# A change to a kernel

A Trainium2 kernel in raw Bass. Each change is traced through the code before it is run; then its result is given, and at the end why.

## The inputs

From the reference program:

~~~python
D_MODEL = 1024
BATCH = 1
SEQ = 512
DEPTH = 2
N_MIXERS = 2
N_GLA = (DEPTH + 1) // 2
N_POOL = DEPTH // 2
EPS = 1e-6
D_FF = 2816
GLA_HEADS = 4
GLA_KD = D_MODEL // 2
GLA_VD = D_MODEL
GLA_DK = GLA_KD // GLA_HEADS
GLA_DV = GLA_VD // GLA_HEADS
GATE_RANK = 16
GATE_TAU = 16.0
CHUNK = 64
POOL_WINDOWS = (2, 4, 8, 16)
POOL_GROUPS = len(POOL_WINDOWS)
POOL_GC = D_MODEL // POOL_GROUPS
MEM_LEN = 256
X_HEADS = 4
X_DH = D_MODEL // X_HEADS
kernel_name = "hybrid_gla_pool_macaron_memxattn"
_drawn_inputs = setup_inputs
def setup_inputs(seed: int = 0) -> dict:
    key = jax.random.key(seed)
    ks = iter(jax.random.split(key, 40))
    def nrm(shape, fan_in):
        return jax.random.normal(next(ks), shape, jnp.float32) * (fan_in ** -0.5)
    def gain(shape):
        return 1.0 + 0.02 * jax.random.normal(next(ks), shape, jnp.float32)
    def small(shape):
        return 0.01 * jax.random.normal(next(ks), shape, jnp.float32)
    D = D_MODEL
    return {
        "x": jax.random.normal(next(ks), (BATCH, SEQ, D), jnp.float32),
        "mem": jax.random.normal(next(ks), (BATCH, MEM_LEN, D), jnp.float32),
        "n_ffn1": gain((DEPTH, D)),
        "ffn1_w_gu": nrm((DEPTH, D, 2 * D_FF), D),
        "ffn1_w_down": nrm((DEPTH, D_FF, D), D_FF),
        "n_mix": gain((DEPTH, D)),
        "gla_w_in": nrm((N_GLA, D, 2 * GLA_KD + 2 * GLA_VD), D),
        "gla_w_g1": nrm((N_GLA, D, GATE_RANK), D),
        "gla_w_g2": nrm((N_GLA, GATE_RANK, GLA_KD), GATE_RANK),
        "gla_b_g": small((N_GLA, GLA_KD)),
        "gla_onorm": gain((N_GLA, GLA_DV)),
        "gla_w_out": nrm((N_GLA, GLA_VD, D), GLA_VD),
        "pool_w": nrm((N_POOL, POOL_GROUPS, POOL_GC, POOL_GC), POOL_GC),
        "pool_b": small((N_POOL, POOL_GROUPS, POOL_GC)),
        "pool_scale": gain((N_POOL, D)),
        "n_xattn": gain((DEPTH, D)),
        "n_mem": gain((DEPTH, D)),
        "x_w_q": nrm((DEPTH, D, D), D),
        "x_w_kv": nrm((DEPTH, D, 2 * D), D),
        "x_w_o": nrm((DEPTH, D, D), D),
        "n_ffn2": gain((DEPTH, D)),
        "ffn2_w_gu": nrm((DEPTH, D, 2 * D_FF), D),
        "ffn2_w_down": nrm((DEPTH, D_FF, D), D_FF),
        "n_final": gain((D,)),
    }
def setup_inputs(seed=0):
    import zlib
    import numpy as np
    out = dict(_drawn_inputs(seed))
    spreads = {}
    factors = {'n_ffn1': 4.032,
     'gla_b_g': 8.0,
     'gla_onorm': 5.109,
     'pool_b': 8.0,
     'pool_scale': 19.359,
     'n_xattn': 8.0,
     'n_mem': 8.0,
     'n_ffn2': 6.351,
     'n_final': 8.442}
    for name, (base, spread) in spreads.items():
        noise = np.random.default_rng([zlib.crc32(name.encode()), seed]).standard_normal(out[name].shape)
        drawn = base * np.exp(spread * noise) if base else spread * noise
        out[name] = __import__('jax').numpy.asarray(drawn.astype(out[name].dtype))
    for name, factor in factors.items():
        out[name] = (out[name] * factor).astype(out[name].dtype)
    return out
~~~

## The kernel

This version passes the check below. Parts that the changes do not touch are left out, as marked.

~~~python
from collections import namedtuple
from contextlib import ExitStack
import concourse.bass as bass
from concourse import mybir
F32 = mybir.dt.float32
F32R = mybir.dt.float32r
I32 = mybir.dt.int32
ALU = mybir.AluOpType
ACT = mybir.ActivationFunctionType
AX_X = mybir.AxisListType.X
P = 128
KB = 1024
def trunk(nc, io, out):
# ... lines 14 to 39 left out
    P1, P5, P6, P4, P2, P7, P3 = range(PRODUCTS)
# ... lines 41 to 78 left out
    def place_ffn(n):
        for part in range(RUNS[n]):
# ... lines 81 to 96 left out
            for pair in range(C // 2):
                for g, (_, rows) in enumerate(HALF_GROUPS):
                    place(("down", n, part, pair, g), 2, 2 if g == 1 else 0, rows)
# ... lines 100 to 164 left out
    def tile(i, q):
        return PER * DOWN_ORDER.index(i) + q
    def down_out(n, part):
        if n == 3:
            return OUTS
        return at[("tile", n, 0) if seven(n) else ("down", n, part, 0, 0)].out
# ... lines 171 to 184 left out
    with ctx:
# ... lines 186 to 204 left out
        raw = sb("raw", [P, 2, C, COLS])
# ... lines 206 to 259 left out
        S = region("S", 52 * KB, [P, 2, DV])
# ... lines 261 to 329 left out
        names = """first_cols_done identity_ready consts_ready mask_ready
                cols_done cols_ready
                w_hi_ready w_lo_ready part_done evacuated x_ready h_hi_ready h_ready sq_ready sq_added
# ... lines 333 to 339 left out
                mem_loaded mem_squared mem_root mem_rms_ready mem_scaled blocks_ready mem_stored m_hi_ready
# ... lines 341 to 350 left out
        sig = namedtuple("Semaphores", names)(*[sem(name) for name in names.split()])
# ... lines 352 to 425 left out
        def form_lo_count(m, i):
            return (sig.form_lo_ready, form_count(m, i)) if i != P3 else (sig.w_lo_ready, mixed_slots[m] + 1)
# ... lines 428 to 433 left out
        CHAIN_ADDED = {0: ((sig.x_stored_even, 0), (sig.x_stored_odd, 0), (sig.x_turned, 0)),
                       1: ((sig.mem_stored, 64 * MT), (sig.tok_loaded, 32), (sig.gain_loaded, 0)),
                       3: ((sig.t1_added, T1_OPENED + 16 * TRANSFERS), (sig.p_loaded_even, 128), (sig.p_loaded_odd, 128))}
        T3_ADDED = {0: ((sig.o_loaded, 0), (sig.p_loaded_even, 0), (sig.p_loaded_odd, 0)),
# ... lines 438 to 471 left out
        def half_columns(n, half):
            first = (half if n == 3 else 1 - half) * SEQ
            return slice(first, first + SEQ)
        def row_tokens(n, second):
            return slice(TH, SEQ) if second == (n == 3) else slice(0, TH)
        def rows_of(n, i, g):
            if (i, g) in RAW_AT:
                return wide(raw[:, raw_slot(n, RAW_AT[i, g])])[:, 0:DOWN_GROUPS[g][1], :]
            return w_rest[:]
        def down_source(n, k):
# ... lines 482 to 486 left out
            return rows_of(n, P3 if i == P7 else i, g)[:, at_q:at_q + nrows, :]
# ... lines 488 to 511 left out
        def _(sp):
# ... lines 513 to 516 left out
            def load(w, split_before, nrows, src):
                if split_before is not None:
                    sp.wait_ge(sig.w_lo_ready, split_before)
# ... lines 520 to 527 left out
            def load_wide(name, weight, half, first_col):
                w = at[name].slot
                sp.wait_ge(sig.w_lo_ready, w - 1)
# ... lines 531 to 533 left out
            def load_down_products(n):
                down = (io.ffn1_w_down, io.ffn2_w_down)[n % 2][n // 2].rearrange("(k p) n -> p k n", p=P)
                w0 = first_tile(n)
                def load_rows(i, g):
# ... lines 538 to 540 left out
                    sp.dma_start(rows_of(n, i, g), down[:, first:first + nrows, half_columns(n, int(i == P3))])\
                      .then_inc(done, 16)
                def load_chain(g):
                    k0, nrows = DOWN_GROUPS[g]
                    sp.dma_start(w_chain[:, k0:k0 + nrows, :], down[:, k0:k0 + nrows, half_columns(n, 0)])\
                      .then_inc(CHAIN_LOADED[n][g][0], 16)
                sp.wait_ge(sig.w_lo_ready, w0 - 1)
                load_rows(P1, 0)
                sp.wait_ge(sig.w_lo_ready, w0)
# ... lines 550 to 552 left out
                sp.wait_ge(sig.w_lo_ready, w0 + tile(P1, 1) + 1)
# ... lines 554 to 556 left out
                sp.wait_ge(sig.w_lo_ready, w0 + tile(P1, 3) + 1)
# ... lines 558 to 560 left out
                for g in range(3):
                    sp.wait_ge(sig.w_lo_ready, w0 + tile(P2, min(2 * g + 1, PER - 1)) + 1)
# ... lines 563 to 571 left out
            def load_ffn(n):
                layer = n // 2
                gu, down = ((io.ffn1_w_gu, io.ffn1_w_down), (io.ffn2_w_gu, io.ffn2_w_down))[n % 2]
# ... lines 575 to 582 left out
                for part in range(RUNS[n]):
                    for s in run_slots(n, part):
# ... lines 585 to 587 left out
                        if w in mixed_slots and by_transfer(mixed_slots.index(w)):
                            load_outer(mixed_slots.index(w), both, s)
                            sp.wait_ge(sig.w_lo_ready, w - 1)
# ... lines 591 to 595 left out
                        if s < 2 and n > 0 and AFTER_SEVEN.get(FEEDS[n]) == n - 1:
                            sp.wait_ge(sig.w_lo_ready, first_tile(n - 1) + tile(P7, 2 * s + 1) + 1)
                        else:
                            sp.wait_ge(sig.w_lo_ready, w - 1)
# ... lines 600 to 605 left out
                    for pair in range(C // 2):
                        for g, (row, nrows) in enumerate(HALF_GROUPS):
                            load_fixed(("down", n, part, pair, g), down[layer], part * HALF + row, nrows, pair * COLS)
# ... lines 609 to 652 left out
        def _(pool):
# ... lines 654 to 699 left out
            def add_squares(f, ms=None):
                for m in ms or range(C):
# ... lines 702 to 708 left out
                    else:
                        pool.wait_ge(sig.sq_added, C * (f - 1) + m)
                        nc.gpsimd.tensor_tensor(acc[:], acc[:], sq[:, m % 2, :], ALU.add).then_inc(sig.sq_added, 1)
# ... lines 712 to 721 left out
                    pool.dma_start(p_raw(h)[:, mt, :].rearrange("p (t s) -> p t s", t=T),
                                   p_scratch[n].rearrange("t (a p) s -> a p t s", a=MT)[mt]).then_inc(p_all_loaded(n)[0], 16)
            def turn_x():
                to = x_scratch.rearrange("(b i) f -> i b f", i=32)
                for m in range(C):
                    if m + 2 < mixed_count(3, 0):
                        add_outer(3, 0, m + 2)
                    pool.wait_ge(sig.x_blocks_ready, C // 2 + m + 1)
                    for a in range(4):
                        f0 = m * P + 32 * a
                        pool.dma_start(to[:, :, f0:f0 + 32],
                                       x_blocks[32 * a:32 * (a + 1), m % 4, :].rearrange("i (b j) -> i b j", j=32))\
                            .then_inc((sig.x_stored_even, sig.x_stored_odd)[m // 2 % 2], 16)
                for l in range(C + 2, mixed_count(3, 0)):
                    add_outer(3, 0, l)
                    if l in X_BACK:
                        half, pair = divmod(X_BACK.index(l), 2)
                        pool.wait_ge(sig.x_stored_even, 48 + (C + 4) * 2 * 16)
                        pool.wait_ge(sig.x_stored_odd, 48 + (C + 4) * 2 * 16)
                        hs, tokens_of = slice(half * SEQ, (half + 1) * SEQ), slice(2 * pair, 2 * pair + 2)
                        pool.dma_start(x_by_token[:, tokens_of, hs],
                                       x_scratch.rearrange("(t p) f -> p t f", p=P)[:, tokens_of, hs])\
                            .then_inc(sig.x_turned, 16)
            def store_o(h):
                n = TURNED.index(h)
                pool.wait_ge(sig.o_blocks_ready, n + 1)
                to = o_scratch[n].rearrange("t (b i) s -> i (t b) s", i=32)
                for a in range(4):
                    pool.dma_start(to[:, :, 32 * a:32 * (a + 1)],
                                   p_blocks[32 * a:32 * (a + 1), :].rearrange("i (b j) -> i b j", j=32))\
                        .then_inc(sig.p_stored, 16)
            def load_o(h):
                n = TURNED.index(h)
                pool.wait_ge(sig.p_stored, 64 * (n + 1))
                for c in range(2):
                    pool.dma_start(u[:, c, :].rearrange("p (t s) -> p t s", t=T),
                                   o_scratch[n].rearrange("t (c p) s -> c p t s", c=2)[c]).then_inc(sig.o_loaded, 16)
            def memory_store():
                columns_of = mem_scratch.rearrange("(b i) t -> i b t", i=32)
                for mt in range(MT):
                    pool.wait_ge(sig.blocks_ready, mt + 1)
                    for a in range(4):
                        tokens_of = slice(mt * P + 32 * a, mt * P + 32 * (a + 1))
                        pool.dma_start(columns_of[:, :, tokens_of],
                                       mem_blocks[32 * a:32 * (a + 1), mt, :].rearrange("i (b j) -> i b j", j=32))\
                            .then_inc(sig.mem_stored, 16)
            def add_outer(n, part, l):
                m, s = mixed_first[n, part] + l, l + first_mixed(n, part)
                before, sums = 16 * transfers_before(m), outer_sums[l % 2]
                up = (io.ffn1_w_gu, io.ffn2_w_gu)[n % 2][n // 2].rearrange("(k p) (g n) -> p k g n", p=P, g=2)[:, :, 1, :]
                pool.wait_ge(sig.t1_loaded, OPENED + before + 16)
                pool.wait_ge(sig.t1_added, T1_OPENED + before)
                pool.dma_start(sums[:, 0], up[:, 0:KH, s * P:(s + 1) * P], accum_op=ALU.add).then_inc(sig.t1_added, 16)
                pool.wait_ge(sig.t3_loaded, before + 16)
                pool.wait_ge(sig.t3_added, T3_OPENED + before)
                pool.dma_start(sums[:, 1], up[:, KH:, s * P:(s + 1) * P], accum_op=ALU.add).then_inc(sig.t3_added, 16)
            def add_run(n, part):
                for l in range(2, mixed_count(n, part)):
                    add_outer(n, part, l)
            def add_down_sums(n):
                down = (io.ffn1_w_down, io.ffn2_w_down)[n % 2][n // 2].rearrange("(k p) n -> p k n", p=P)
                w0 = first_tile(n)
                def add_chain(g, first, half):
                    k0, nrows = DOWN_GROUPS[g]
                    pool.dma_start(w_chain[:, k0:k0 + nrows, :], down[:, first + k0:first + k0 + nrows, half_columns(n, half)],
                                   accum_op=ALU.add).then_inc(CHAIN_ADDED[n][g][0], 16)
                pool.wait_ge(sig.product_done, PRODUCTS_DONE[n])
                pool.wait_ge(sig.form_lo_ready, FORMS_DONE[n])
                for g in range(3):
                    pool.wait_ge(CHAIN_LOADED[n][g][0], CHAIN_LOADED[n][g][1] + 16)
                    if g == 2:
                        pool.wait_ge(sig.w_lo_ready, w0 + tile(P1, 2 * g + 1) + 1)
                    add_chain(g, 0, 1)
                if n == 3:
                    pool.dma_start(final_gain[:], io.n_final.unsqueeze(0).broadcast_to([P, D])).then_inc(sig.gain_loaded, 16)
                for g in range(3):
                    pool.wait_ge(sig.w_lo_ready, w0 + tile(P5, 2 * g + 1) + 1)
                    pool.wait_ge(CHAIN_ADDED[n][g][0], CHAIN_ADDED[n][g][1] + 16)
                    add_chain(g, HALF, 1)
                def add_fourth(g):
# ... lines 802 to 808 stand in the diff
                        .then_inc(T3_ADDED[n][g][0], 16)
                add_fourth(0)
                add_fourth(1)
                add_third(0)
                add_third(1)
                add_third(2)
                add_fourth(2)
            row = 0
            pool.wait_ge(sig.h_ready, C)
            for vec in rows:
                pool.dma_start(vec_rows[row:row + vec.shape[0], :], vec).then_inc(vec_loaded, 16)
                row += vec.shape[0]
            pool.dma_start(g1[:], io.gla_w_g1[0].rearrange("(k p) r -> p k r", p=P)).then_inc(gates_loaded, 16)
            for part in range(6):
                pool.dma_start(g2[part * RANK:(part + 1) * RANK, :], io.gla_w_g2[0]).then_inc(gates_loaded, 16)
            add_run(0, 0)
            add_down_sums(0)
            pool.wait_ge(sig.form_lo_ready, FORMS_DONE[0] + tile(P7, PER))
            pool.dma_start(mem_tok[:], io.mem[0].rearrange("(t p) d -> p t d", p=P)).then_inc(sig.mem_loaded, 16)
            pool.wait_ge(sig.norm_summed, 1)
            nc.gpsimd.memset(scan_mask[:], 1.0).then_inc(sig.scanmask_ready, 1)
            pool.wait_ge(sig.scanmask_ready, 1)
            nc.gpsimd.memset(scan_mask[:].rearrange("p (n c) -> p n c", c=P)[:, :, 0:1], 0.0)\
              .then_inc(sig.scanmask_ready, 1)
            nc.gpsimd.memset(acc[:], 0.0).then_inc(sig.at_zeroed, 1)
            pool.wait_ge(sig.norm_ready, RMS_FEEDS.index(1) + 1)
            pool.dma_start(rms_scratch.rearrange("t p -> (t p)").unsqueeze(0), rms[0:1, :]).then_inc(sig.tok_loaded, 16)
            pool.wait_ge(sig.tok_loaded, 16)
            pool.dma_start(rms_tok[:], rms_scratch.rearrange("t p -> p t"), allow_slow_non_contiguous=True)\
                .then_inc(sig.tok_loaded, 16)
            memory_store()
            store_o(0)
            load_o(0)
            store_o(2)
            pool.wait_ge(sig.mem_stored, MT * 4 * 16)
            pool.wait_ge(sig.qin_ready, HEADS)
            pool.wait_ge(sig.decay_ready, HEADS)
            pool.dma_start(mem_cols[0][:], mem_scratch.rearrange("(c p) t -> p c t", p=P)).then_inc(sig.mem_loaded, 16)
            load_o(2)
            add_squares(2)
            for h in range(HEADS):
                turn_p(0, h)
            add_squares(3)
            add_run(1, 0)
            add_down_sums(1)
            pool.dma_start(mem_cols[1][:], mem_scratch.rearrange("(c p) t -> p c t", p=P)).then_inc(sig.mem_loaded, 16)
            add_run(2, 0)
            add_run(2, 1)
            bands()
            add_squares(5, range(6))
            store_x(4)
            store_x(5)
            load_x_turned(0, sig.x_turned)
            add_squares(5, (6,))
            store_x(6)
            add_squares(5, (7,))
            store_x(7)
            load_x_turned(1, sig.gain_loaded)
            add_squares(6)
            for h in range(2):
                turn_p(1, h)
            add_squares(7)
            turn_x()
            add_down_sums(3)
        @block.tensor
        def _(pe):
            def chunk_bank(o):
                if o >= 4:
                    pe.wait_ge(sig.evacuated, o - 3)
                return o % 4
            def weights(s, kk, c):
                cs = slice(c * P, (c + 1) * P)
                return w_hi[:, s, kk, cs], w_lo[:, s, kk, cs]
            def project(name, right, nrows=C, k0=0, feed=None, n=SEQ, middle=None, new=None, within=None):
                w = at[name].slot
                pe.wait_ge(sig.w_lo_ready, w + 1)
                if feed is not None:
                    banks = [chunk_bank(at[name].out + c) for c in range(2)]
                    for kk in range(nrows):
                        pe.wait_ge(sig.h_ready, H_BASE[feed] + kk + 1)
# ... lines 889 to 908 left out
            def project_wide(name, outs, half, left, tiles):
                w = at[name].slot
                pe.wait_ge(sig.w_lo_ready, w + 1)
# ... lines 912 to 946 left out
            def down_ready(n, k):
                i, last_slot = DOWN_ORDER[k // PER], mixed_end(n, 0) - 1
                pe.wait_ge(sig.form_lo_ready, FORMS_DONE[n] + k + 1)
                pe.wait_ge(sig.w_lo_ready, first_tile(n) + k + 1)
# ... lines 951 to 1016 left out
            def first_project():
# ... lines 1018 to 1027 left out
                for kk in range(C):
                    pe.wait_ge(sig.h_ready, kk + 1)
                    if kk in FIRST:
# ... lines 1031 to 1033 left out
                        else:
                            pe.wait_ge(sig.w_lo_ready, 1)
# ... lines 1036 to 1042 left out
            def second_project():
                name = ("gu", 0, 1)
                for c in range(2):
                    bank = at[name].out + c
                    for kk in range(C):
                        if c == 0 and kk == 0:
                            pe.wait_ge(sig.first_w_lo, PIECES)
                        if c == 0 and kk == C // 2:
                            pe.wait_ge(sig.w_lo_ready, 2)
# ... lines 1052 to 1077 left out
            def mixed_slot(n, part, l, j=None):
# ... lines 1079 to 1107 left out
                pe.wait_ge(sig.w_lo_ready, count(1, mixed_slots[m] + 1))
# ... lines 1109 to 1115 left out
            def half_down(n, part):
                w0, o0 = at["down", n, part, 0, 0].slot, at["down", n, part, 0, 0].out
                end = mixed_end(n, part)
                with pe.Fori(0, 2) as i:
                    for pair in range(2):
                        if pair == 1:
                            pe.wait_ge(sig.mixed_dve_step, dve_step(end - 1, C21_TAKEN))
                        for g, (k0, nrows) in enumerate(HALF_GROUPS):
                            s = 2 * pair + g
                            pe.wait_ge(sig.w_lo_ready, w0 + s + 1 + 4 * i)
                            pe.wait_ge(sig.mid_ready, FC * n + HALF * part + k0 + nrows)
                            for c in range(2):
# ... lines 1128 to 1132 left out
                                for kk in range(nrows):
                                    last = three_products(ps[:, o % 4, :], weights(area[w0 + s], kk, c),
# ... lines 1135 to 1284 left out
            def first_cross_out(i):
                name = ("xo", i, 0)
                w = at[name].slot
                pe.wait_ge(sig.w_lo_ready, w + 1)
# ... lines 1289 to 1302 left out
            def project_cross_out(i, pair):
                name = ("xo", i, pair)
                w = at[name].slot
                pe.wait_ge(sig.w_lo_ready, w + 1)
# ... lines 1307 to 1330 left out
            def project_pool():
                w = at["pool"].slot
                pe.wait_ge(sig.w_lo_ready, w + 1)
# ... lines 1334 to 1408 left out
        def _(act):
# ... lines 1410 to 1521 left out
                        form_hi(m, P4, sig.product_done, product_count(m, P4))
                        high_silu(m - 1, s - 1)
                    if following:
                        form_hi(m + 1, P2, sig.product_done, product_count(m, P2))
                    elif seven(n):
                        down_form_hi(n, 0)
                        down_hi(n, 0)
                    act.wait_ge(sig.mixed_dve_step, dve_step(m, C11_TAKEN))
                    nc.scalar.activation(t[:, s % 2, 0:TH], t[:, s % 2, 0:TH], ACT.Silu).then_inc(sig.mixed_act_step, 1)
                    if l > 0:
                        half_mid_hi(m - 1, s - 1)
                    elif part == 0:
                        plain_mid_hi(s - 1)
                    if following:
                        form_hi(m + 1, P7, sig.product_done, product_count(m, P7))
                if seven(n):
                    down_form_hi(n, 1)
                    down_hi(n, 1)
                    for k in (2, 3):
                        down_form_hi(n, k)
                    down_hi(n, 2)
                    high_silu(m, s)
                    return
                split_hi((w + 1) % 2, area[w + 1], loaded[w + 1], product_count(m, P3), slot_rows[w + 1],
                         sig.product_done)
                high_silu(m, s)
                half_mid_hi(m, s)
            def opening():
                split_next(at["gu", 0, 0].slot)
                first_square(3)
                first_root()
                x_sums_hi(0, 0)
                scale_x(0, 1)
                load_silu()
                for c in range(2):
                    act.wait_ge(sig.evacuated, at["gu", 0, 0].out + c + 1)
                    nc.scalar.activation(t[:, c, :], t[:, c, :], ACT.Silu).then_inc(sig.silu_done, 1)
                x_sums_hi(0, 1)
                scale_x(0, 2)
                split_next(at["gu", 0, 1].slot)
                x_sums_hi(0, 2)
                scale_x(0, 3)
                x_sums_hi(0, 3)
                split_next(at["gu", 0, 2].slot)
            def ffn(n, between=None):
                if n == 0:
                    opening()
                else:
                    if FEEDS[n] not in AFTER_SEVEN:
                        norm_root(FEEDS[n])
                        x_sums_hi(FEEDS[n], 3)
                    split_next(at["gu", n, 0].slot)
                    load_silu()
                for part in range(RUNS[n]):
                    mixed_run(n, part)
                    if part == 1 and between is not None:
                        between()
                    if seven(n):
                        down_products(n)
                        continue
                    f = FEED_AFTER[n]
                    for pair in range(C // 2):
                        split_next(at["down", n, part, pair, 0].slot)
                        w = at["down", n, part, pair, 1].slot
                        if part == 1:
                            feed(f, 2 * pair)
                            feed(f, 2 * pair + 1)
                            split_next(w)
                        elif pair < 3:
                            split_next(w)
                        if (n, part, pair) == (2, 1, 1):
                            band_split()
            def down_hi(n, k):
                i, q = DOWN_ORDER[k // PER], k % PER
                g, last_slot = q // 2, mixed_end(n, 0) - 1
                if (i, g) in RAW_AT:
                    r = RAW_AT[i, g]
                    act.wait_ge(raw_loaded[raw_slot(n, r)], raw_count(n, r))
                elif i == P1:
                    act.wait_ge(CHAIN_LOADED[n][2][0], CHAIN_LOADED[n][2][1] + 16)
# ... lines 1602 to 1608 stand in the diff
                    act.wait_ge(sig.product_done, (product_count(last_slot, P5), product_count(last_slot, P2),
                                                   product_count(last_slot, P3), PRODUCTS_DONE[n])[k])
                else:
                    act.wait_ge(sig.part_done, down_part(n) + 2 * (k - 3))
                hi_part(down_w(n, w_hi, k), down_source(n, k)).then_inc(sig.w_hi_ready, 1)
            def down_form_hi(n, k):
                i, q = DOWN_ORDER[k // PER], k % PER
                last_slot, last_row = mixed_end(n, 0) - 1, sum(DOWN_TILES[q]) - 1
                row_sums, before = ROW_SUMS[n]
                if i in (P1, P2):
                    act.wait_ge(*row_ready(n, last_row + (HALF if i == P2 else 0)))
                elif i in (P5, P4):
                    act.wait_ge(sig.mixed_dve_step, dve_step(last_slot, GATED))
                    act.wait_ge(row_sums, before + HALF)
                else:
                    act.wait_ge(row_sums, before + HALF + PER * (P6, P3, P7).index(i) + q + 1)
                in_ring = k - extra_forms(n)
                if in_ring < 0 and n == 3:
                    act.wait_ge(sig.x_turned, 48 + 16 + 64)
                elif 0 <= in_ring < 8:
                    act.wait_ge(sig.product_done, product_count(last_slot, (P5, P6, P7, P3)[in_ring // 2]))
                elif in_ring >= 8:
                    act.wait_ge(sig.part_done, down_part(n) + 2 * (k - 7 + 2 - extra_forms(n)))
                hi_part(down_forms(n, first_hi_forms, s_hi, k), down_form_source(n, k)).then_inc(sig.form_hi_ready, 1)
            def down_products(n):
                down_hi(n, 3)
                for k in range(LAST_TILE):
                    if k == 12 and n == 3:
                        nc.scalar.activation(idle[:], eps[:], ACT.Sqrt)
                    if k >= 4:
                        down_hi(n, k)
                    if k + 4 < LAST_TILE:
                        down_form_hi(n, k + 4)
                    if n < 3:
                        if k == 4 and n == 0:
                            gates_split()
                        if k == 12:
                            nc.scalar.activation(idle[:], eps[:], ACT.Sqrt)
                        if k == LAST_TILE - 2:
                            if n == 1:
                                scale_x(FEED_AFTER[n], 0)
                                scale_x(FEED_AFTER[n], 1)
                            feed_square(FEED_AFTER[n], 0)
                        continue
                    if k == 18:
                        for tt in (0, 1):
                            token_squares(early(tt), tt, evacuated_after(3, P2) - 1 + tt)
                    if k in (34, 35):
                        tt = k - 34
                        token_squares(1 - early(tt), tt, evacuated_after(3, P3) - 1 + tt)
                        token_root(tt)
                    if k in (37, 38):
                        token_out(k - 37)
                if n == 3:
                    for tt in (2, 3):
                        token_squares(early(tt), tt, evacuated_after(3, P7) - 5 + tt)
                if n < 3:
                    feed_after_products(n)
            def feed_after_products(n):
                f, w = FEED_AFTER[n], first_tile(n) + LAST_TILE
                for m in range(1, KH):
                    feed_square(f, m)
                act.wait_ge(sig.w_lo_ready, w)
                for m in range(KH):
                    act.wait_ge(*x_final(f, m))
                    feed_hi(f, m)
                if n == 1:
                    scale_x(f, 2)
                split_hi(w % 2, area[w], loaded[w], slot_end[w - 3], C)
                if n == 1:
                    scale_x(f, 3)
                for m in range(KH, C):
                    act.wait_ge(*x_final(f, m))
                    feed_hi(f, m)
                for m in range(KH, C):
                    feed_square(f, m)
                if n == 0:
                    sums_hi(f)
                split_hi((w + 1) % 2, area[w + 1], loaded[w + 1], slot_end[w - 1], C)
                norm_root(f)
# ... lines 1689 to 1830 left out
            def memory_root():
                act.wait_ge(sig.mem_loaded, 16)
# ... lines 1833 to 1843 left out
            def memory(i):
                act.wait_ge(sig.mem_loaded, 16 * (i + 2))
# ... lines 1846 to 2107 left out
        def _(dve):
# ... lines 2109 to 2112 left out
            def split_lo(s, to, hi_count, nrows):
                dve.wait_ge(sig.w_hi_ready, hi_count)
                lo_part(w_lo[:, to, 0:nrows, :], raw[:, s, 0:nrows, :], w_hi[:, to, 0:nrows, :])\
                    .then_inc(sig.w_lo_ready, 1)
# ... lines 2117 to 2123 left out
            def form_lo(m, i):
                w = mixed_slots[m]
                dve.wait_ge(*form_hi_count(m + int(i == P4), i))
                lo_part(form(w_lo, w, i), form_source(w, i), form(w_hi, w, i))\
                    .then_inc(sig.w_lo_ready if i == P3 else sig.form_lo_ready, 1)
            def sum_columns(m):
# ... lines 2130 to 2135 left out
                nc.vector.tensor_tensor(outer_sums[in_run[m] % 2][:], *outer_columns(w), ALU.add)\
                  .then_inc(sig.w_sum_ready, 1)
            def sum_three(m):
# ... lines 2139 to 2141 left out
                nc.vector.tensor_tensor(inner_sums[:, 0], quarter(mixed_slots[m], 1, 1), outer_sums[in_run[m] % 2][:, 0],
                                        ALU.add).then_inc(sig.w_sum_ready, 1)
            def sum_four(m):
# ... lines 2145 to 2150 left out
                nc.vector.tensor_tensor(inner_sums[:, 1], quarter(mixed_slots[m], 1, 0), inner_sums[:, 0], ALU.add)\
                  .then_inc(sig.w_sum_ready, 1)
            def sum_x(f, kk):
# ... lines 2154 to 2166 left out
                nc.vector.scalar_tensor_tensor(x_sums[:, 3, :], x[:, kk + KH, low], gain(f, kk + KH), x_sums[:, 1, :],
                                               ALU.mult, ALU.add).then_inc(sig.x_sum_step, 1)
# ... lines 2169 to 2184 left out
            def sum_x_last(f, kk):
                low, sums = slice(0, TH), x_sums_early[:, kk]
                dve.wait_ge(sig.x_sum_step, OPENED + 4 * KH * FEEDS.index(f) + 12)
                nc.vector.scalar_tensor_tensor(sums[:, 3, :], x[:, kk + KH, low], gain(f, kk + KH), sums[:, 1, :],
                                               ALU.mult, ALU.add).then_inc(sig.x_sum_step, 1)
# ... lines 2190 to 2212 left out
            def mixed_run(n, part):
# ... lines 2214 to 2262 left out
                def high_gated(m, s):
                    dve.wait_ge(sig.silu_done, FC * n + s + 1)
                    dve.wait_ge(sig.mixed_dve_step, dve_step(m, C22_READY))
                    if seven(n):
                        gated(mid[:, s, TH:], t[:, s % 2, TH:], sq[:, s % 2, 0:TH], s).then_inc(sig.mixed_dve_step, 1)
                        if n == 3 and s >= HALF:
                            dve.wait_ge(sig.mixed_dve_step, dve_step(m, GATED))
                            nc.vector.tensor_tensor(mid[:, s - HALF, TH:], mid[:, s - HALF, TH:], mid[:, s, TH:], ALU.add)\
# ... lines 2271 to 2274 left out
                def mid_scaled(s):
# ... lines 2276 to 2280 left out
                    if s >= HALF:
                        second = row_tokens(n, True)
                        dve.wait_ge(sig.mid_ready, FC * n + s + 1)
                        nc.vector.tensor_tensor(mid[:, s - HALF, second], mid[:, s - HALF, second], mid[:, s, second],
                                                ALU.add).then_inc(ROW_SUMS[n][0], 1)
# ... lines 2286 to 2381 left out
            def window_counts():
                nc.vector.memset(inv_count[:, 0, :], 1.0).then_inc(sig.counts_ready, 1)
                dve.wait_ge(sig.counts_ready, 1)
                nc.vector.tensor_tensor_scan(inv_count[:, 3, :], inv_count[:, 0, :], inv_count[:, 0, :], 0.0, ALU.mult,
                                             ALU.add).then_inc(sig.counts_ready, 1)
# ... lines 2387 to 2421 left out
            def ffn(n, between=None):
# ... lines 2423 to 2430 left out
                for part in range(RUNS[n]):
# ... lines 2432 to 2434 left out
                    def residual(m):
                        name = ("down", n, part, m // 2, 1)
# ... lines 2437 to 2443 left out
                        nc.vector.tensor_tensor(x[:, m, :], x[:, m, :], t[:, c, :], ALU.add)\
# ... lines 2445 to 2451 left out
                    for pair in range(C // 2):
# ... lines 2453 to 2456 left out
                        split_next(at["down", n, part, pair, 0].slot)
                        w = at["down", n, part, pair, 1].slot
# ... lines 2459 to 2510 left out
            def down_lo(n, k):
                dve.wait_ge(sig.w_hi_ready, first_tile(n) + k + 1)
                lo_part(down_w(n, w_lo, k), down_source(n, k), down_w(n, w_hi, k)).then_inc(sig.w_lo_ready, 1)
# ... lines 2514 to 2543 left out
            def take_product(n, i, tokens_of=range(T)):
                dve.wait_ge(sig.evacuated, evacuated_after(n, i) - len(POSTS[i]))
                for tt, half, sign in POSTS[i]:
# ... lines 2547 to 2549 left out
                    if n < 3:
# ... lines 2551 to 2553 left out
                        nc.vector.scalar_tensor_tensor(now, ps[:, bank, :].rearrange("p (c n) -> p c n", c=2), 0.5 * sign, now,
                                                       ALU.mult, ALU.add).then_inc(sig.evacuated, 1)
# ... lines 2556 to 2559 left out
                    nc.vector.scalar_tensor_tensor(now, ps[:, bank, :], (rms_tok if sign > 0 else rms_neg)[:, tt:tt + 1], now,
                                                   ALU.mult, ALU.add).then_inc(sig.evacuated, 1)
# ... lines 2562 to 2658 left out
            def add_square(f, m):
                dve.wait_ge(sig.sq_ready, C * (f - 1) + m + 1)
                if m == 1:
# ... lines 2662 to 2664 left out
                    nc.vector.tensor_tensor(acc[:], square_of(f, 0), square_of(f, 1), ALU.add).then_inc(sig.sq_added, 2)
                    return
                dve.wait_ge(sig.sq_added, C * (f - 1) + m)
                nc.vector.tensor_tensor(acc[:], acc[:], square_of(f, m), ALU.add).then_inc(sig.sq_added, 1)
            def plain_residual(name, f, m):
                bank = part(name, m % 2)
                nc.vector.tensor_tensor(x[:, m, :], ps[:, bank, :], x[:, m, :], ALU.add).then_inc(sig.evacuated, 1)
# ... lines 2672 to 2679 left out
            def gates_sum(pair):
# ... lines 2681 to 2686 left out
                for c in range(2):
                    nc.vector.tensor_tensor_scan(b[:, 2 * pair + c, :], scan_mask[:], ln[:, c, :], 0.0, ALU.mult, ALU.add)\
# ... lines 2689 to 2742 left out
            def states(h):
# ... lines 2744 to 2746 left out
                for n in range(T - 1):
# ... lines 2748 to 2753 left out
                    else:
                        dve.wait_ge(sig.s_ready, 3 * h + n)
                        nc.vector.scalar_tensor_tensor(S[:, n % 2, :], S[:, (n - 1) % 2, :], decay[:, n:n + 1], update,
                                                       ALU.mult, ALU.add).then_inc(sig.s_ready, 1)
# ... lines 2758 to 2947 left out
            def windows(g):
# ... lines 2949 to 2956 left out
                for n, step in enumerate(steps):
# ... lines 2958 to 2960 left out
                    nc.vector.tensor_tensor(dst[:, :, PAD:], src[:, :, PAD:], src[:, :, PAD - step:PAD + SEQ - step],
                                            ALU.add).then_inc(sig.window_ready, 1)
# ... lines 2963 to 2997 left out
            def pool_output(m):
                dve.wait_ge(sig.evacuated, at["pool"].out + m + 1)
                nc.vector.tensor_tensor(x[:, m, :], x[:, m, :], t[:, m % 2, :], ALU.add).then_inc(sig.x_ready, 1)
# ... lines 3001 to 3015 left out
            for m in range(C):
                if m in FIRST:
# ... lines 3018 to 3023 left out
                    lo_part(w_lo[:, 0, rows_now, :], raw[:, 0, rows_now, :], w_hi[:, 0, rows_now, :])\
                        .then_inc(sig.first_w_lo if r < PIECES - 1 else sig.w_lo_ready, 1)
# ... lines 3026 to 3033 left out
            lo_part(w_lo[:, 1, C // 2:, :], raw[:, 1, C // 2:, :], w_hi[:, 1, C // 2:, :]).then_inc(sig.w_lo_ready, 1)
# ... lines 3035 to 3169 left out
def kernel(**inputs):
# ... lines 3171 to 3175 left out
    for name, value in inputs.items():
        array = np.ascontiguousarray(value)
        arrays[f"in_{name}"] = array
        io[name] = nc.dram_tensor(f"in_{name}", array.shape, mybir.dt.from_np(array.dtype), kind="ExternalInput").ap()
# ... lines 3180 to 3184 left out
~~~

## The check

Each version is built for the chip and then run in the instruction-level simulator with its race detector on. The run must end, and the outputs must be finite and agree with the reference within bounds. A version can fail by a data race, a semaphore race, a deadlock, NaN or inf, wrong values, a read of memory that it has not written, or a refusal by the build. The simulator fills memory that was never written with NaN and refuses most reads of bytes that still belong to an earlier tile.

## Change 1, to the kernel above

~~~diff
--- before.py
+++ after.py
@@ -802,7 +802,15 @@
                     pool.wait_ge(sig.w_lo_ready, w0 + tile(P6, 2 * g + 1) + 1)
                     pool.wait_ge(CHAIN_ADDED[n][g][0], CHAIN_ADDED[n][g][1] + 32)
                     add_chain(g, HALF, 0)
+                def add_third_rows(q):
+                    pool.wait_ge(sig.w_lo_ready, w0 + tile(P3, q) + 1)
+                    pool.dma_start(rows_of(n, P3, 0)[:, 2 * q:2 * q + 2, :], down[:, 2 * q:2 * q + 2, half_columns(n, 1)],
+                                   accum_op=ALU.add).then_inc((T3_ADDED[n][0][0], sig.mem_loaded)[q], 16)
                 def add_third(g):
+                    if (n, g) == (3, 0):
+                        add_third_rows(0)
+                        add_third_rows(1)
+                        return
                     k0, nrows = DOWN_GROUPS[g]
                     pool.wait_ge(sig.w_lo_ready, w0 + tile(P3, 2 * g + 1) + 1)
                     pool.dma_start(rows_of(n, P3, g), down[:, k0:k0 + nrows, half_columns(n, 1)], accum_op=ALU.add)\
@@ -1602,7 +1610,10 @@
                 elif i in (P2, P3):
                     act.wait_ge(REST_LOADED[n][0], REST_LOADED[n][1] + (16 if i == P2 else 32))
                 elif i == P7:
-                    act.wait_ge(T3_ADDED[n][g][0], T3_ADDED[n][g][1] + 16)
+                    if (n, q) == (3, 1):
+                        act.wait_ge(sig.mem_loaded, 16 + 16)
+                    else:
+                        act.wait_ge(T3_ADDED[n][g][0], T3_ADDED[n][g][1] + 16)
                 else:
                     act.wait_ge(CHAIN_ADDED[n][g][0], CHAIN_ADDED[n][g][1] + 16 * ((P5, P6, P4).index(i) + 1))
                 if k < 4:
~~~

### Trace

**Step 1. The hunks.**
- Hunk 1a adds `add_third_rows(q)`. It waits on `sig.w_lo_ready`, then issues an accumulate DMA into `rows_of(n, P3, 0)[:, 2q:2q+2, :]`. It increments `T3_ADDED[n][0][0]` for q=0 and `sig.mem_loaded` for q=1, by 16 each.
- Hunk 1b: for (n, g) == (3, 0), `add_third` makes two such calls in place of one DMA over the group.
- Hunk 2: in `down_hi`, product P7, for (n, q) == (3, 1), ACT waits `sig.mem_loaded >= 16 + 16` in place of the `T3_ADDED` wait. All other P7 tiles keep the old wait.

**Step 2. Do the two pieces cover the old rows, and is the operand legal?**
The old DMA moved `DOWN_GROUPS[0]`, rows k0 to k0+nrows. With D_FF = 2816 there are 22 row blocks of 128, so HALF is 11. `g = q // 2` maps tiles 0 and 1 to group 0. The definitions of `DOWN_GROUPS` and `DOWN_TILES` are left out; groups of 4, 4 and 3 rows with two-row tiles fit HALF = 11 and the two tiles per group. On that reading q=0 covers rows 0:2 and q=1 covers rows 2:4. Source and destination carry the same row slice, and the column half is unchanged. The DMA is issued from GpSimd with `accum_op`, and the Trainium skill's DMA page ties accumulation to SWDGE (GpSimd), so the engine is legal. The two destinations are disjoint, so the hazard between overlapping accumulates does not arise between them.

**Step 3. Can the early start of a piece overwrite bytes that P3 still reads?**
For q=0 the wait is `w0 + tile(P3, 0) + 1`. `down_lo` waits on `w_hi_ready`, reads `down_source(n, k)`, then increments `w_lo_ready`. That count therefore covers both the hi read and the lo read of P3 tile 0, which are rows 0:2. For q=1 the wait is `tile(P3, 1) + 1`, which is the same bound as the old `2*g+1` with g=0. The write-after-read side closes on these waits.

**Step 4. What value does `mem_loaded` hold when n=3 begins?**
The printed increments on the pool queue, in order:
- `mem_tok` load after `add_down_sums(0)`: 0 to 16.
- `mem_cols[0]` load before `load_o(2)`: 16 to 32.
- `mem_cols[1]` load after `add_down_sums(1)`: 32 to 48.

The ACT waits agree: `memory_root` waits 16, and `memory(i)` waits `16 * (i + 2)`, which is 32 for i=0 and 48 for i=1. So ACT has itself seen 48 in the second layer's memory work, before the last FFN. The new DMA takes the semaphore from 48 to 64.

**Step 5. What does the new wait require?**
`act.wait_ge(sig.mem_loaded, 16 + 16)` asks for 32. That was reached when `mem_cols[0]` landed, in layer 0. The completion of `add_third_rows(1)` is value 64. No printed line clears `mem_loaded`. The wait is therefore met on arrival and says nothing about the new DMA.

**Step 6. Does something else order ACT's read after that DMA?**
The read is `hi_part(down_w(n, w_hi, k), down_source(n, k))` with i = P7, q = 1. `down_source` maps P7 to `rows_of(n, P3, g)`, so it reads the rows that the q=1 DMA rewrites. Candidates:
- The preceding tile (P7, q=0) waits `T3_ADDED[3][0]` at base + 16. For n=3 that increment now comes from the q=0 DMA alone. The q=1 DMA is issued after it, so that count says nothing about the later one. Even on one queue an earlier DMA's completion would not order the later one's data; by the Trainium skill's "DMA: Bandwidth & Descriptors", the DMA's own full semaphore count shows that its data has landed.
- The `part_done` wait, `down_part(n) + 2 * (k - 3)`, counts matmul work that frees the w_hi slot. PE's `down_ready` waits on `form_lo_ready` and `w_lo_ready`. Neither comes from the q=1 DMA.
- (P7, q=2) waits on the group 1 semaphore, but that comes later in ACT's stream.
- DVE's `down_lo` for this tile waits only on `w_hi_ready`, which comes from ACT's own read. It inherits the same gap.

No printed wait names 64 on `mem_loaded`.

**Step 7. Is the DMA really able to overlap the read?**
Pool runs `add_fourth(0)`, `add_fourth(1)`, then `add_third(0)`, with waits on `w_lo_ready` before the third-product pieces. ACT at P7 tile 1 has passed P3 tile 1 and its PE waits. The DMA may have landed in a typical timing if several tiles of matmul work lie between. That is distance, not order. The accumulate reads and later writes its bytes, with no bound from ACT's side. If the ACT read came first, it would take raw P3 rows without the added half and P7 would be wrong. In either timing the DMA write and the ACT read (and DVE's) of those rows are unordered.

**Step 8. Is the semaphore itself raced?**
`mem_loaded` goes 48 to 64 by one DMA. The wait for 48 in `memory(1)` precedes the n=3 work: P3 tile 1's `w_lo_ready` count depends on ACT having issued that tile's hi part, after `memory(1)`. So the new increment cannot help to meet an old wait. The new wait at 32 was met long before, so no rival increment is involved. For q=0, `T3_ADDED[3][0]` still gets one increment of 16, so any later count on it stays whole. No wait is left unmet, so no hang follows.

**Step 9. Weighing.**
Coverage, legality, write-after-read and counts close. The fault is the threshold: 32 where the new DMA's completion is 64. ACT's read of rows 2:4 for (P7, 1) at n=3, and DVE's lo read behind it, have nothing ordering them after the accumulate DMA. The missing order exists on every schedule, so a race detector should meet it first; wrong values are only possible, by timing. The forecast is a data race on the P3/P7 row buffer.

Verdict before the run: it fails with a data race (chance of passing: 4 in 100).

### Result

The version failed with a data race.

~~~text
RaceCondition: Single-core race (core 0)
READ(raw) without proper synchronization with prior op WRITE(raw) that updates mem_loaded to 64, but this READ only waited on mem_loaded >= 48. The prior op is SDMA packets on SWDGE queue 0 (qPoolDynamic) engines 0,1,2,3,4,5,6,7,8,9,10,11,12,13,14,15 (#294 on engine 0).
Prior Instruction I-1776 :  PL DMACopy wait:S[w_lo_ready]>=267 out=[dt.float32@raw_set+3072:[[4096, 128], [512, 2], [1, 512]]] in=[dt.float32@in_ffn2_w_down_set+3146240:[[1024, 128], [131072, 2], [1, 512]]] queue=qPoolDynamic mode=Copy oob_is_err=True cce_op=AluOpType.add single_packet=False ant_dge_precooked=False  update:S[mem_loaded]+=16
Current Instruction I-14881 : ACT Activation wait:S[part_done]>=432 out=[dt.float32r@w_hi_set+1024:[[4096, 128], [1, 1024]]] in=[dt.float32@raw_set+3072:[[4096, 128], [1, 1024]], 0, 1, 0] func=ActivationFunctionType.Copy  update:S[w_hi_ready]++1
~~~

## Trying a fix

Steps 5 and 6 found this fault. I-1776, the q=1 accumulate, raises `mem_loaded` from 48 to 64; I-14881 reads the same `raw` bytes at 3072 with only 48 known. Its threshold, `16 + 16`, must be 64, the full count; the semaphore can stay.

~~~diff
--- before.py
+++ after.py
@@ -1612,5 +1612,5 @@
                 elif i == P7:
                     if (n, q) == (3, 1):
-                        act.wait_ge(sig.mem_loaded, 16 + 16)
+                        act.wait_ge(sig.mem_loaded, 48 + 16)
                     else:
                         act.wait_ge(T3_ADDED[n][g][0], T3_ADDED[n][g][1] + 16)
~~~

The three printed loads bring `mem_loaded` to 48, so 64 needs the whole q=1 DMA. ACT then reads after it, and DVE follows through `w_hi_ready`. The DMA waits only on P3's `w_lo_ready` counts, as the group's DMA did, so no cycle appears. A left-out increment of `mem_loaded` would shift the count, but the message's own 64 agrees. A hidden second fault remains possible, though tile 0 keeps its own semaphore and full count. Chance of passing: 95 in 100.

The patched version passed the check.

The run confirms that waiting for 64 orders ACT's read of the second piece after its accumulate, and that the wait is reached; the patched version was not run on a chip. The patch cures the fault and keeps both pieces and their separate semaphores. It gives up no part of the change, only the early read that was the fault. No other printed place needs the same repair.

## Why change 1 failed

The deciding rule is that a DMA's own semaphore shows its data landed only at the DMA's full completion count, and on a reused semaphore that count is added to everything already there. The rule on landing is in the Trainium skill's "DMA: Bandwidth & Descriptors".

Before the change, one DMA covered both tiles, and the wait on `T3_ADDED[n][g][1] + 16` guarded both. After it, that count shows only the first piece.

A chip has the same gap: a late DMA would give P7 rows without the added half.

The trace in hindsight. Steps 4, 5 and 6 decided the case and hold: the sum of the earlier increments, the threshold that was already met, and the lack of any other order. Step 2 rested on a reading of the left-out `DOWN_GROUPS` and `DOWN_TILES`; the reported access patterns settle that the second piece is two rows and coincides with the tile that ACT reads. They also bear out step 6's reading of the partly left-out `down_source`. Step 8 relied on a left-out call order for `memory(1)`; the count that the message credits to ACT agrees with it. DVE's read, raised in step 6, is not named by the message; in the patched version it follows ACT's ordered read through `w_hi_ready`.

To carry over. When a DMA signals a semaphore that other work also raises, sum every other increment that can land before the DMA's own. Unless something else orders the reader, check that its threshold is at least that total plus the DMA's full 16, since a lower threshold can be met before the data has landed.
